# A change to a kernel

A Trainium2 kernel in Tile for eight cores. Each change is traced through the code before it is run; then its result is given, and at the end why.

## The inputs

From the reference program:

~~~python
D_MODEL = 2048
BATCH = 1
SEQ = 256
DEPTH = 2
N_META = 16
GRID_W = 64
GLA_HEADS = 4
GLA_DK = 128
GLA_DV = 256
GLA_RANK = 16
GLA_TAU = 16.0
GLA_CHUNK = 64
NA_HEADS = 16
NA_DH = 64
NA_WIN_H = 8
NA_WIN_W = 16
NA_QB = 16
NA_KB = 32
D_FF = 4 * D_MODEL
DEEPNORM_ALPHA = (2 * DEPTH) ** 0.25
DEEPNORM_BETA = (8 * DEPTH) ** -0.25
LN_EPS = 1e-5
MIX_WIDTH = GLA_HEADS * GLA_DV + NA_HEADS * NA_DH
PROJ_SIZES = (GLA_HEADS * GLA_DK, GLA_HEADS * GLA_DK, GLA_HEADS * GLA_DV, GLA_HEADS * GLA_DV,
              2 * GLA_RANK, NA_HEADS * NA_DH, NA_HEADS * NA_DH, NA_HEADS * NA_DH)
kernel_name = "hybrid_gla_natten_deepnorm_encoder"
_drawn_inputs = setup_float32
def setup_float32(seed: int = 0) -> dict:
    key = jax.random.key(0)
    ks = jax.random.split(key, 14)
    nrm = jax.random.normal
    f32 = jnp.float32
    p_total = sum(PROJ_SIZES)
    return {
        "x": nrm(ks[0], (BATCH, SEQ, D_MODEL), f32),
        "meta": nrm(ks[1], (N_META, D_MODEL), f32),
        "w_in": nrm(ks[2], (DEPTH, D_MODEL, p_total), f32) * D_MODEL ** -0.5,
        "gla_w_up": nrm(ks[3], (DEPTH, 2, GLA_RANK, GLA_HEADS * GLA_DK), f32) * GLA_RANK ** -0.5,
        "gla_b_up": 0.1 * nrm(ks[4], (DEPTH, 2, GLA_HEADS * GLA_DK), f32),
        "gla_norm_w": 1.0 + 0.02 * nrm(ks[5], (DEPTH, GLA_DV), f32),
        "na_rel_bias": 0.1 * nrm(ks[6], (DEPTH, NA_HEADS, 2 * NA_WIN_H - 1, 2 * NA_WIN_W - 1), f32),
        "w_out": nrm(ks[7], (DEPTH, MIX_WIDTH, D_MODEL), f32) * (MIX_WIDTH ** -0.5 * DEEPNORM_BETA),
        "ln1_w": 1.0 + 0.02 * nrm(ks[8], (DEPTH, D_MODEL), f32),
        "ln1_b": 0.02 * nrm(ks[9], (DEPTH, D_MODEL), f32),
        "w_ff1": nrm(ks[10], (DEPTH, D_MODEL, D_FF), f32) * D_MODEL ** -0.5,
        "w_ff2": nrm(ks[11], (DEPTH, D_FF, D_MODEL), f32) * (D_FF ** -0.5 * DEEPNORM_BETA),
        "ln2_w": 1.0 + 0.02 * nrm(ks[12], (DEPTH, D_MODEL), f32),
        "ln2_b": 0.02 * nrm(ks[13], (DEPTH, D_MODEL), f32),
    }
def setup_float32(seed=0):
    import zlib
    import numpy as np
    out = dict(_drawn_inputs(seed))
    spreads = {}
    factors = {'gla_b_up': 6.293, 'gla_norm_w': 8.0, 'na_rel_bias': 8.0}
    for name, (base, spread) in spreads.items():
        noise = np.random.default_rng([zlib.crc32(name.encode()), seed]).standard_normal(out[name].shape)
        drawn = base * np.exp(spread * noise) if base else spread * noise
        out[name] = __import__('jax').numpy.asarray(drawn.astype(out[name].dtype))
    for name, factor in factors.items():
        out[name] = (out[name] * factor).astype(out[name].dtype)
    return out
def setup_inputs():
    return {k: jnp.asarray(v).astype(jnp.bfloat16) for k, v in setup_float32(0).items()}
~~~

## The kernel

This version passes the check below. Parts that the changes do not touch are left out, as marked.

~~~python
from concourse import mybir, bass
AX = ("core_a", "core_b", "hbm")
NC8 = 8
T = 272
TP = 274
NM = 16
D = 2048
KT = 16
DEPTH = 2
ALPHA = (2 * DEPTH) ** 0.25
EPS = 1e-5
NEG = -30000.0
LEVELS = [32, 64, 128, 256]
def input_shard_spec():
    return {
        "gla_w_up": (None, None, None, ("core_a", "core_b")),
        "gla_b_up": (None, None, ("core_a", "core_b")),
        "gla_norm_w": (None, "hbm"),
        "na_rel_bias": (None, AX, None, None),
        "w_out": (None, None, AX),
        "w_ff1": (None, None, AX),
        "w_ff2": (None, AX, None),
    }
def mk(ap, off, dims):
    return bass.AP(ap.tensor, ap.offset + off, [list(ap.ap[0])] + [list(d) for d in dims])
def kernel(tc, ins, outs):
    nc = tc.nc
    bf = mybir.dt.bfloat16
    f32 = mybir.dt.float32
    u16 = mybir.dt.uint16
    ACT = mybir.ActivationFunctionType
    OP = mybir.AluOpType
    AXX = mybir.AxisListType.X
    G = [list(range(NC8))]
    V, S, P, PE, SY = nc.vector, nc.scalar, nc.gpsimd, nc.tensor, nc.sync
    out = outs[0]
    with (
# ... lines 38 to 45 left out
        tc.tile_pool(name="dr", bufs=1, space=bass.MemoryType.DRAM) as drp,
    ):
# ... lines 48 to 54 left out
        prow = cp.tile([32, 128], bf, name="prow")
        lrow = cp.tile([128, 128], bf, name="lrow")
        wup = cp.tile([32, DEPTH, 2, 128], bf, name="wup")
        V.memset(prow[:], 0.0)
        V.memset(wup[:], 0.0)
        LN = ("ln1_w", "ln1_b", "ln2_w", "ln2_b")
        for i, n in enumerate(LN):
            S.dma_start(out=lrow[32 * i:32 * i + 32, :], in_=ins[n][:, :].rearrange("l (f p) -> (l f) p", p=128))
        S.dma_start(out=prow[16:18, :], in_=ins["gla_norm_w"][:, :])
        S.dma_start(out=prow[18:22, :], in_=ins["gla_b_up"][:, :, :].rearrange("l z p -> (l z) p"))
        for z in range(2):
            S.dma_start(out=wup[16 * z:16 * z + 16, :, z, :], in_=ins["gla_w_up"][:, z].rearrange("l r p -> r l p"))
        stage_x = ap.tile([128, 2, 8, T], bf, name="stage_x", tag="stage")
        xtok = stage_x[:].rearrange("p a b c -> p (a b c)")[:, 0:4096].rearrange("p (a d) -> p a d", a=2)
        mtok = wp.tile([16, D], bf, name="mtok", tag="s3")
        SY.dma_start(out=xtok[:, 0, :], in_=ins["x"][0, 0:128, :])
        SY.dma_start(out=xtok[:, 1, :], in_=ins["x"][0, 128:256, :])
        SY.dma_start(out=mtok[:], in_=ins["meta"][:, :])
        NCOL = 928
        SEG = {"lr": 0, "gq": 32, "gk": 160, "gv": 288, "nq": 416, "nk": 544, "nv": 672, "gr": 800}
        def gate(dma, inst):
            if inst is not None:
                tc.add_manual_dep(dma.ins, inst.ins.name, mybir.DependencyInfo(mybir.DependencyClass.Sync, mybir.DependencyReason.DATA), reason="pace")
        def chunks_win(l, slot_tag, halves):
            wt = wp.tile([128, KT, NCOL], bf, name=f"win{l}", tag=slot_tag)
            wsrc = ins["w_in"][l].rearrange("(kt p) c -> p kt c", p=128)
            col = {
                "lr": 3072, "gq": hd128, "gk": hd128 + 512, "gv": pid128 + 1024, "gr": pid128 + 2048,
                "nq": pid128 + 3104, "nk": pid128 + 4128, "nv": pid128 + 5152,
            }
            win[l] = wt
            todo = []
            for n in ORDER:
                w = 32 if n == "lr" else 128
                c = col[n]
                nh = 1 if n == "lr" else halves
                st = KT // nh
                for h in range(nh):
                    ks = slice(h * st, h * st + st)
                    src = wsrc[:, ks, c:c + w] if isinstance(c, int) else wsrc[:, ks, bass.ds(c, w)]
                    todo.append((wt[:, ks, SEG[n]:SEG[n] + w], src))
            return todo
        def chunks_wout(l):
            wt = wp.tile([128, KT, 256], bf, name=f"wout{l}", tag=f"wout{l}")
            wout[l] = wt
            src = ins["w_out"][l].rearrange("(kt p) c -> p kt c", p=128)
            return [(wt[:, k:k + 8, :], src[:, k:k + 8, :]) for k in range(0, KT, 8)]
        def chunks_ff1(l, tag):
            wt = wp.tile([128, KT, 1024], bf, name=f"ff1{l}", tag=tag)
            wff1[l] = wt
            src = ins["w_ff1"][l].rearrange("(kt p) c -> p kt c", p=128)
            return [(wt[:, k:k + 8, c:c + 256], src[:, k:k + 8, c:c + 256]) for c in range(0, 1024, 256) for k in (0, 8)]
        def chunks_ff2(l, tag):
            wt = wp.tile([128, 8, 2048], bf, name=f"ff2{l}", tag=tag)
            wff2[l] = wt
            src = ins["w_ff2"][l].rearrange("(kt p) c -> p kt c", p=128)
            return [(wt[:, k:k + 1, :], src[:, k:k + 1, :]) for k in range(8)]
        def pump(todo, n, inst=None):
            for _ in range(min(n, len(todo))):
                o, i = todo.pop(0)
                d = SY.dma_start(out=o, in_=i)
                gate(d, inst)
        win = [None, None]
        wout = [None, None]
        wff1 = [None, None]
        wff2 = [None, None]
        ORDER = ("lr", "gq", "gk", "nq", "nk", "gv", "nv", "gr")
        q_win0 = chunks_win(0, "s1", 1)
        pump(q_win0, 99)
        ident = cp.tile([128, 128], bf, name="ident")
        P.memset(ident[:], 1.0)
        P.affine_select(out=ident[:], in_=ident[:], pattern=[[1, 128]], compare_op=OP.is_equal, fill=0.0, base=0, channel_multiplier=-1)
        ones_b = cp.tile([128, 1], bf, name="ones_b")
        V.memset(ones_b[:], 1.0)
        lnc = cp.tile([8, 128], f32, name="lnc")
        V.memset(lnc[:], 1.0 / D)
        lnm = cp.tile([8, 128], f32, name="lnm")
        V.memset(lnm[:], -1.0 / D)
        epsc = cp.tile([128, 1], f32, name="epsc")
        V.memset(epsc[:], EPS)
        blk = ap.tile([8, 4, 128], f32, name="blk", tag="asb")
        P.memset(blk[:], 1.0 / 256)
        P.affine_select(out=blk[:], in_=blk[:], pattern=[[-2, 4], [0, 128]], compare_op=OP.is_ge, fill=0.0, base=0, channel_multiplier=1)
        P.affine_select(out=blk[:], in_=blk[:], pattern=[[2, 4], [0, 128]], compare_op=OP.is_ge, fill=0.0, base=1, channel_multiplier=-1)
        pairm = cp.tile([8, 128], f32, name="pairm")
        mdiag = cp.tile([128, 4, 128], bf, name="mdiag")
        P.memset(mdiag[:], 1.0)
        for i in range(4):
            v = mdiag[:, i, :].rearrange("p (b u) -> p b u", u=16)
            P.affine_select(out=v, in_=v, pattern=[[-16, 8], [0, 16]], compare_op=OP.is_ge, fill=0.0, base=0, channel_multiplier=1)
            P.affine_select(out=v, in_=v, pattern=[[16, 8], [0, 16]], compare_op=OP.is_ge, fill=0.0, base=15, channel_multiplier=-1)
            sg = 1 if i % 2 == 0 else -1
            P.affine_select(out=mdiag[:, i, :], in_=mdiag[:, i, :], pattern=[[sg, 128]], compare_op=OP.is_ge, fill=0.0, base=0, channel_multiplier=-sg)
        rsb = wp.tile([64, 28, 128], bf, name="rsb", tag="s2")
        V.memset(rsb[:], NEG)
        rb = ins["na_rel_bias"]
        for l in range(DEPTH):
            for h in range(2):
                src = rb[l, h, 4:11, :].partition_broadcast(64)
                P.dma_start(out=rsb[:, (2 * l + h) * 7:(2 * l + h) * 7 + 7, 48:79], in_=src)
        scr = drp.tile([64, 3584], bf, name="scr")
        P.dma_start(out=scr[:], in_=rsb[:].rearrange("c a b -> c (a b)"))
        bt = cp.tile([128, 4, 6, 64], bf, name="bt")
        for half in range(2):
            for lh in range(4):
                base = scr[:]
                src = bass.AP(base.tensor, base.offset + lh * 896 + (1 - half) * 128 + 63, [[3583, 64], [128, 6], [1, 64]])
                P.dma_start(out=bt[64 * half:64 * half + 64, lh, :, :], in_=src)
        wmask = cp.tile([128, 64], bf, name="wmask")
        P.memset(wmask[:], 0.0)
        for half in range(2):
            pr = slice(64 * half, 64 * half + 64)
            P.affine_select(out=wmask[pr, 0:48], in_=wmask[pr, 0:48], pattern=[[1, 48]], compare_op=OP.is_ge, fill=NEG, base=8, channel_multiplier=-1)
            P.affine_select(out=wmask[pr, 16:64], in_=wmask[pr, 16:64], pattern=[[-1, 48]], compare_op=OP.is_ge, fill=NEG, base=7 - 16, channel_multiplier=1)
        btv = bt[:].rearrange("p a b c -> p (a b) c")
        P.tensor_tensor(out=btv, in0=btv, in1=mk(wmask[:], 0, [[0, 24], [1, 64]]), op=OP.add)
        k0 = cp.tile([128, 2, T], bf, name="k0")
        q0 = cp.tile([128, 2, T], bf, name="q0")
        P.memset(k0[:], 0.0)
        P.memset(q0[:], 0.0)
        td = cp.tile([128, 4, 128], bf, name="td")
        tt = cp.tile([16, 2, 16], bf, name="tt")
        P.memset(td[:], 0.0)
        P.memset(tt[:], 0.0)
        C = cp.tile([128, 2 * (T + 1)], f32, name="C")
        V.memset(C[:], 0.0)
        ga = cp.tile([128, 5, 2, 17], f32, name="ga")
        V.memset(ga[:], 0.0)
        onesT = cp.tile([128, 1], f32, name="onesT")
        V.memset(onesT[:], 1.0)
        V.tensor_copy(pairm[:], blk[:, bass.ds(hd, 1), :].rearrange("p a b -> p (a b)"))
        def lncol(which, l, j):
            return pown[:, 2 * which + l, j:j + 1]
        hT = ap.tile([128, KT, TP], bf, name="hT")
        ex = ap.tile([128, 16, T], bf, name="ex", tag="ex")
        hown = ap.tile([128, 2, T], f32, name="hown")
        for g in range(0, KT, 3):
            n = min(3, KT - g)
            pt = pa.tile([128, 3, T], bf, name="pt", tag="pa")
# ... lines 194 to 202 left out
        pp = pa.tile([128, 32], bf, name="pp", tag="pa")
        PE.transpose(pp[:], prow[:], ident[0:32, 0:32])
        pcol = cp.tile([128, 32], f32, name="pcol")
        V.tensor_copy(pcol[:], pp[:])
        pl = pa.tile([128, 128], bf, name="pl", tag="pa")
        PE.transpose(pl[:], lrow[:], ident[:])
        wcol = cp.tile([128, 128], bf, name="wcol")
        V.tensor_copy(wcol[:], pl[:])
        pown = cp.tile([128, 8, 2], f32, name="pown")
        V.tensor_copy(pown[:], wcol[:].rearrange("p (a f) -> p a f", f=16)[:, :, bass.ds(pid2, 2)])
        id2 = cp.tile([2, 2], f32, name="id2")
        V.tensor_copy(id2[:], ident[0:2, 0:2])
        V.tensor_copy(hown[:], hT[:, bass.ds(pid2, 2), 0:T])
        q_out0 = chunks_wout(0)
        pump(q_out0, 99)
        q_ff10 = chunks_ff1(0, "s2")
        pump(q_ff10, 99)
        def allgather(dst, src, pattern="R p f -> S p R f"):
            with tc.collective(replica_groups=G, shared_outs=[dst], sems=1) as cc:
                (recv,) = cc.sems
                inc = cc.remote_dma_broadcast_einops(dst, src, remote_sem=recv, repeat=pattern)
                cc.wait_inc(recv, inc, acquire=[dst])
        def alltoall(dst, src):
            with tc.collective(replica_groups=G, shared_outs=[dst], sems=1) as cc:
                (recv,) = cc.sems
                inc = cc.remote_dma_broadcast_einops(dst, src, remote_sem=recv, rearrange="R p S f -> S p R f")
                cc.wait_inc(recv, inc, acquire=[dst])
        st_rx = ap.tile([8, 2, T], f32, name="st_rx")
        ss_rx = ap.tile([8, T], f32, name="ss_rx")
        def layernorm(z, which, l, lo):
            n = T - lo
            zb = t1.tile([128, 2, T], bf, name="zb", tag="zb")
            sq = t1.tile([128, 2, T], bf, name="sq", tag="sq")
            V.tensor_copy(zb[:, :, lo:], z[:, :, lo:])
            S.activation(out=sq[:, :, lo:], in_=z[:, :, lo:], func=ACT.Square)
            st = ap.tile([1, 2, T], f32, name="st", tag="lg")
            for i, src in enumerate((zb, sq)):
                ps = pa.tile([128, 512], f32, name="ps_st", tag="pa")
                for j in range(2):
                    PE.matmul(ps[0:1, 0:n], lhsT=ones_b[:], rhs=src[:, j, lo:], start=(j == 0), stop=(j == 1))
                V.tensor_copy(st[:, i, lo:], ps[0:1, 0:n])
            allgather(st_rx[:, :, lo:], st[:, :, lo:], "R p a f -> S (R p) a f")
            mu = pa.tile([128, 512], f32, name="mu", tag="pa")
            e2 = pa.tile([128, 512], f32, name="e2", tag="pa")
            PE.matmul(mu[:, 0:n], lhsT=lnc[:], rhs=st_rx[:, 0, lo:], start=True, stop=True)
            PE.matmul(e2[:, 0:n], lhsT=lnc[:], rhs=st_rx[:, 1, lo:], start=True, stop=True)
            msq = t1.tile([128, T], f32, name="msq", tag="rm")
            rstd = t1.tile([128, T], f32, name="rstd", tag="rstd")
            S.activation(out=msq[:, 0:n], in_=mu[:, 0:n], func=ACT.Square)
            V.scalar_tensor_tensor(out=rstd[:, 0:n], in0=e2[:, 0:n], scalar=EPS, in1=msq[:, 0:n], op0=OP.add, op1=OP.subtract)
            V.tensor_scalar(out=rstd[:, 0:n], in0=rstd[:, 0:n], scalar1=EPS, scalar2=None, op0=OP.max)
            S.activation(out=rstd[:, 0:n], in_=rstd[:, 0:n], func=ACT.Ln)
            S.activation(out=rstd[:, 0:n], in_=rstd[:, 0:n], func=ACT.Exp, scale=-0.5)
            zc = ap.tile([128, 2, T], f32, name="zc", tag="xg")
            for j in range(2):
                V.tensor_tensor(out=zc[:, j, 0:n], in0=z[:, j, lo:], in1=mu[:, 0:n], op=OP.subtract)
                V.tensor_tensor(out=zc[:, j, 0:n], in0=zc[:, j, 0:n], in1=rstd[:, 0:n], op=OP.mult)
                V.tensor_scalar(out=hown[:, j, lo:], in0=zc[:, j, 0:n], scalar1=lncol(2 * which, l, j), scalar2=lncol(2 * which + 1, l, j), op0=OP.mult, op1=OP.add)
            hb = t1.tile([128, 2, T], bf, name="hb", tag="zb")
            S.copy(hb[:, :, lo:], hown[:, :, lo:])
            dst8 = mk(hT[:], lo, [[2 * TP, 8], [TP, 2], [1, n]])
            allgather(dst8, hb[:, :, lo:], "R p j f -> S p R j f")
        negmu = ap.tile([128, T], f32, name="negmu")
        rstd_ = ap.tile([128, T], f32, name="rstd_")
        lnv = ap.tile([128, T], f32, name="lnv")
        def ln_send(z, j, which, l, lo):
            n = T - lo
            zw = tp.tile([128, T], bf, name="zw")
            S.activation(out=zw[:, 0:n], in_=z[:, j, lo:], func=ACT.Copy, scale=lncol(2 * which, l, j))
            allgather(mk(hT[:], j * TP + lo, [[2 * TP, 8], [1, n]]), zw[:, 0:n])
            if j == 0:
                stt["zb"] = t1.tile([128, 2, T], bf, name="zb", tag="zb")
                stt["sq"] = t1.tile([128, 2, T], bf, name="sq", tag="sq")
            V.tensor_copy(stt["zb"][:, j, lo:], z[:, j, lo:])
            S.activation(out=stt["sq"][:, j, lo:], in_=z[:, j, lo:], func=ACT.Square)
        stt = {}
        def ln_stats(z, which, l, lo, rows):
            n = T - lo
            st = ap.tile([1, 2, T], f32, name="st", tag="lg")
            for i, src in enumerate((stt["zb"], stt["sq"])):
                ps = pa.tile([128, 512], f32, name="ps_st", tag="pa")
                for j in range(2):
                    PE.matmul(ps[0:1, 0:n], lhsT=ones_b[:], rhs=src[:, j, lo:], start=(j == 0), stop=(j == 1))
                V.tensor_copy(st[:, i, lo:], ps[0:1, 0:n])
            allgather(st_rx[:, :, lo:], st[:, :, lo:], "R p a f -> S (R p) a f")
            mu = pa.tile([128, 512], f32, name="mu", tag="pa")
            e2 = pa.tile([128, 512], f32, name="e2", tag="pa")
            PE.matmul(mu[:, 0:n], lhsT=lnm[:], rhs=st_rx[:, 0, lo:], start=True, stop=True)
            PE.matmul(e2[:, 0:n], lhsT=lnc[:], rhs=st_rx[:, 1, lo:], start=True, stop=True)
            S.copy(negmu[:, lo:], mu[:, 0:n])
            msq = t1.tile([128, T], f32, name="msq", tag="rm")
            S.activation(out=msq[:, lo:], in_=mu[:, 0:n], func=ACT.Square)
            V.scalar_tensor_tensor(out=lnv[:, lo:], in0=e2[:, 0:n], scalar=EPS, in1=msq[:, lo:], op0=OP.add, op1=OP.subtract)
            V.tensor_scalar(out=lnv[:, lo:], in0=lnv[:, lo:], scalar1=EPS, scalar2=None, op0=OP.max)
            S.activation(out=lnv[:, lo:], in_=lnv[:, lo:], func=ACT.Ln)
            S.activation(out=rstd_[:, lo:], in_=lnv[:, lo:], func=ACT.Exp, scale=-0.5)
            mr = None
            if rows:
                sd = t1.tile([2, T], f32, name="sd", tag="rm")
                mr = cp.tile([2, T], bf, name="mr")
                S.activation(out=sd[:], in_=lnv[0:2, :], func=ACT.Exp, scale=0.5)
                V.tensor_scalar(out=sd[:], in0=sd[:], scalar1=id2[:, 1:2], scalar2=None, op0=OP.mult)
                V.scalar_tensor_tensor(out=mr[:], in0=negmu[0:2, :], scalar=id2[:, 0:1], in1=sd[:], op0=OP.mult, op1=OP.add)
            for j in range(2):
                P.tensor_tensor(out=hown[:, j, lo:], in0=z[:, j, lo:], in1=negmu[:, lo:], op=OP.add)
                P.tensor_tensor(out=hown[:, j, lo:], in0=hown[:, j, lo:], in1=rstd_[:, lo:], op=OP.mult)
                P.tensor_scalar(out=hown[:, j, lo:], in0=hown[:, j, lo:], scalar1=lncol(2 * which, l, j), scalar2=lncol(2 * which + 1, l, j), op0=OP.mult, op1=OP.add)
            return mr
        def set_wb(which, l):
            for i in range(2):
                c = (2 * which + i) * 32 + 16 * l
                V.tensor_copy(hT[:, :, T + i], wcol[:, c:c + 16])
        for l in range(DEPTH):
            last = l == DEPTH - 1
            lo = NM if last else 0
            nt = T - lo
            W = win[l]
            q_rest = []
            def proj(name, w=128):
                ps = pm.tile([128, 512], f32, name="ps_proj", tag="pm")
                for k in range(KT):
                    mm = PE.matmul(ps[0:w, 0:T], lhsT=W[:, k, SEG[name]:SEG[name] + w], rhs=hT[:, k, 0:T], start=(k == 0), stop=(l == 0 and k == KT - 1))
                    if l == 1 and k % 8 == 0:
                        if name == "lr" and k == 0:
                            pump(q_pre, 99, mm)
                            q_rest.extend(chunks_wout(1))
                            q_rest.extend(chunks_ff1(1, "s2"))
                        elif name not in ("gr",):
                            pump(q_rest, 1, mm)
                if l == 1:
                    PE.matmul(ps[0:w, 0:T], lhsT=cdr[:, SEG[name]:SEG[name] + w], rhs=mr[:], start=False, stop=True)
                return ps
            def evac(dst, ps, scale=1.0, w=128):
                if l == 0:
                    S.activation(out=dst, in_=ps[0:w, 0:T], func=ACT.Copy, scale=scale)
                elif scale == 1.0:
                    V.tensor_tensor(out=dst, in0=ps[0:w, 0:T], in1=rstd_[0:w, :], op=OP.mult)
                else:
                    V.scalar_tensor_tensor(out=dst, in0=ps[0:w, 0:T], scalar=scale, in1=rstd_[0:w, :], op0=OP.mult, op1=OP.mult)
            ps_lr = proj("lr", 32)
            lr = tp.tile([32, T], bf, name="lr")
            evac(lr[:], ps_lr, w=32)
            xg = ap.tile([128, 2, T], f32, name="xg", tag="xg")
            lg = ap.tile([128, 2, T], f32, name="lg", tag="lg")
            for z in range(2):
                psg = pa.tile([128, 512], f32, name="psg", tag="pa")
                PE.matmul(psg[:, 0:T], lhsT=wup[:, l, z, :], rhs=lr[:], start=True, stop=True)
                i = 18 + 2 * l + z
                V.tensor_scalar(out=xg[:, z, :], in0=psg[:, 0:T], scalar1=pcol[:, i:i + 1], scalar2=-159.0, op0=OP.add, op1=OP.max)
# ... lines 352 to 358 left out
            q2 = ap.tile([128, 2, T], bf, name="q2", tag="q2")
# ... lines 360 to 362 left out
            kk = ap.tile([128, T], bf, name="kk")
            evac(kk[:], ps_k)
            Ca = C[:]
            dg = tp.tile([128, 2, T], f32, name="arg", tag="arg")
            V.tensor_tensor(out=mk(dg[:], 0, [[T, 2], [16, 17], [1, 16]]), in0=mk(Ca, 1, [[T, 2], [16, 17], [1, 16]]), in1=mk(Ca, 8, [[273, 2], [16, 17], [0, 16]]), op=OP.subtract)
            E = ap.tile([128, 4, T], bf, name="E")
# ... lines 369 to 375 left out
            gx = tp.tile([128, 5, 2, 17], f32, name="gx")
            S.activation(out=gx[:], in_=ga[:], func=ACT.Abs)
            gb = tp.tile([128, 5, 2, 17], bf, name="gb")
            S.activation(out=gb[:], in_=gx[:], func=ACT.Exp, scale=-1.0 / 16)
            qd = ap.tile([128, 2, T], bf, name="qd")
            kd = ap.tile([128, 2, T], bf, name="kd")
            V.tensor_tensor(out=qd[:], in0=E[:, 0:2, :], in1=q2[:], op=OP.mult)
            V.tensor_tensor(out=kd[:], in0=E[:, 2:4, :], in1=mk(kk[:], 0, [[0, 2], [1, T]]), op=OP.mult)
            kt_ = ap.tile([128, 4, 2, T], bf, name="kt_", tag="u")
            qt_ = ap.tile([128, 4, 2, T], bf, name="qt_", tag="z")
            for li, SS in enumerate(LEVELS):
                H, nb, p16 = SS // 2, 256 // SS, SS // 16
                hb = p16 // 2
                for z in range(2):
                    for dst, src, late in (((kt_, kd, z == 1), (qt_, qd, z == 0)) if li else ((k0, kd, z == 1), (q0, qd, z == 0))):
                        o = H if late else 0
                        dd = [[SS, nb], [16, hb], [1, 16]]
                        V.tensor_tensor(out=mk(dst[:], (2 * max(li - 1, 0) + z) * T + o, dd), in0=mk(src[:], z * T + o, dd), in1=mk(gb[:], (2 * li + z) * 17 + (hb if late else 0), [[p16, nb], [1, hb], [0, 16]]), op=OP.mult)
            for z in range(2):
                for dst, src, late in ((kt_, kd, z == 1), (qt_, qd, z == 0)):
                    o, nb = (256, 1) if late else (0, 16)
                    dd = [[16, nb], [1, 16]]
                    V.tensor_tensor(out=mk(dst[:], (6 + z) * T + o, dd), in0=mk(src[:], z * T + o, dd), in1=mk(gb[:], (8 + z) * 17 + o // 16, [[1, nb], [0, 16]]), op=OP.mult)
            ps_nq = proj("nq")
            nq = ap.tile([128, T], bf, name="nq")
            evac(nq[:], ps_nq, 0.125)
            ps_nk = proj("nk")
            nk = ap.tile([128, T], bf, name="nk")
            evac(nk[:], ps_nk)
            npt = []
            for hh in range(2):
                pr = slice(64 * hh, 64 * hh + 64)
                ps4 = []
                for qt in range(2):
                    sp = pn.tile([128, 512], f32, name="sp", tag="pn")
                    PE.matmul(sp[:, 0:T], lhsT=nq[pr, 16 + 128 * qt:144 + 128 * qt], rhs=nk[pr, :], start=True, stop=False)
                    bsl = bt[:, 2 * l + hh, 2 - 2 * qt:6 - 2 * qt, :].rearrange("p a b -> p (a b)")
                    PE.matmul(sp[:, 16:T], lhsT=ident[:], rhs=bsl, start=False, stop=True)
                    nmx = tp.tile([128, 1], f32, name="nmx")
                    V.tensor_reduce(out=nmx[:], in_=sp[:, 0:T], axis=AXX, op=OP.max, negate=True)
                    pe_ = tp.tile([128, T], bf, name="pe_")
                    sm = tp.tile([128, 1], f32, name="sm")
# ... lines 418 to 421 left out
                if not last:
                    sp = pn.tile([128, 512], f32, name="sp", tag="pn")
                    PE.matmul(sp[0:16, 0:16], lhsT=nq[pr, 0:16], rhs=nk[pr, 0:16], start=True, stop=True)
                    nmx = tp.tile([128, 1], f32, name="nmx")
                    V.tensor_reduce(out=nmx[0:16], in_=sp[0:16, 0:16], axis=AXX, op=OP.max, negate=True)
                    pem = tp.tile([16, 16], bf, name="pem")
                    sm = tp.tile([128, 1], f32, name="sm")
# ... lines 429 to 431 left out
                pT = pn.tile([128, 3, T], bf, name="pT", tag="pn")
                for qt in range(2):
                    for i, (c0, cn) in enumerate(((16, 128), (144, 128), (0, 16))):
                        PE.transpose(pT[0:cn, i, 16 + 128 * qt:144 + 128 * qt], ps4[qt][:, c0:c0 + cn], ident[:])
                if not last:
                    PE.transpose(pT[0:16, 2, 0:16], pem[:], ident[0:16, 0:16])
                pts = tp.tile([128, 3, T], bf, name="pts")
                V.tensor_copy(pts[:, 0:2, 16:], pT[:, 0:2, 16:])
                S.copy(pts[0:16, 2, lo:], pT[0:16, 2, lo:])
                npt.append(pts)
            ps_v = proj("gv")
            vT = tp.tile([128, T], bf, name="vT")
            evac(vT[:], ps_v)
            pv = pa.tile([128, 3, 128], bf, name="pv", tag="pa")
            PE.transpose(pv[:, 0, :], vT[:, 0:128], ident[:])
            PE.transpose(pv[:, 1, :], vT[:, 128:256], ident[:])
            PE.transpose(pv[0:16, 2, :], vT[:, 256:272], ident[:])
            gvt = ap.tile([128, 3, 128], bf, name="gvt")
            V.tensor_copy(gvt[:, 0:2, :], pv[:, 0:2, :])
            V.tensor_copy(gvt[0:16, 2, :], pv[0:16, 2, :])
            ps_nv = proj("nv")
            nvT = tp.tile([128, T], bf, name="vT")
            evac(nvT[:], ps_nv)
            pv = pa.tile([128, 3, 128], bf, name="pv", tag="pa")
            PE.transpose(pv[:, 0, :], nvT[:, 16:144], ident[:])
            PE.transpose(pv[:, 1, :], nvT[:, 144:272], ident[:])
            PE.transpose(pv[0:16, 2, :], nvT[:, 0:16], ident[:])
            nvt = ap.tile([128, 3, 128], bf, name="nvt")
            V.tensor_copy(nvt[:, 0:2, :], pv[:, 0:2, :])
            V.tensor_copy(nvt[0:16, 2, :], pv[0:16, 2, :])
            ps_r = proj("gr")
            rm = t1.tile([128, T], f32, name="rm", tag="rm")
            rw = ap.tile([128, T], f32, name="rw")
            sr = ap.tile([128, T], f32, name="sr")
            rr = sr
            evac(rr[:], ps_r)
            V.tensor_scalar(out=rm[:], in0=rr[:], scalar1=-80.0, scalar2=None, op0=OP.max)
            S.activation(out=rw[:], in_=rr[:], func=ACT.Copy, scale=pcol[:, 16 + l:17 + l])
            S.activation(out=rm[:], in_=rm[:], func=ACT.Exp, scale=-1.0)
            S.activation(out=rm[:], in_=rm[:], func=ACT.Ln, bias=1.0)
            S.activation(out=rm[:], in_=rm[:], func=ACT.Exp, scale=-1.0)
            V.tensor_tensor(out=sr[:], in0=rw[:], in1=rm[:], op=OP.mult)
            FB = pa.tile([128, 4, 128], f32, name="FB", tag="pa")
            for s in range(2):
                for z in range(2):
                    PE.matmul(FB[:, 2 * s + z, :], lhsT=kd[:, z, 128 * s:128 * s + 128], rhs=qd[:, z, 128 * s:128 * s + 128], start=True, stop=True)
            V.copy_predicated(td[:], mdiag[:].bitcast(u16), FB[:])
            A = [pa.tile([128, 512], f32, name=f"A{i}", tag="pa") for i in range(3)]
            for s in range(2):
                o = 128 * s
                for z in range(2):
                    K_, Q_ = kt_[:, 1, z], qt_[:, 1, z]
                    ko, qo = (0, 64) if z == 0 else (64, 0)
                    PE.matmul(A[s][ko:ko + 64, o + qo:o + qo + 64], lhsT=K_[:, o + ko:o + ko + 64], rhs=Q_[:, o + qo:o + qo + 64], start=True, stop=True)
                    K_, Q_ = kt_[:, 0, z], qt_[:, 0, z]
                    for i in range(2):
                        ko, qo = (64 * i, 64 * i + 32) if z == 0 else (64 * i + 32, 64 * i)
                        PE.matmul(A[s][ko:ko + 32, o + qo:o + qo + 32], lhsT=K_[:, o + ko:o + ko + 32], rhs=Q_[:, o + qo:o + qo + 32], start=True, stop=True, tile_position=(0, ko))
                for i in range(4):
                    for z in range(2):
                        K_, Q_ = k0[:, z], q0[:, z]
# ... lines 493 to 501 left out
            asb = ap.tile([128, 3, T], bf, name="asb", tag="asb")
            S.copy(asb[:, 0, :], A[0][:, 0:T])
            V.tensor_copy(asb[:, 1, :], A[1][:, 0:T])
            S.copy(asb[0:16, 2, 0:256], A[2][0:16, 0:256])
            V.copy_predicated(tt[:], mdiag[0:16, 0:2, 0:16].bitcast(u16), A[2][0:16, 256:288].rearrange("p (a b) -> p a b", a=2))
            ps_o = pm.tile([128, 512], f32, name="ps_o", tag="pm")
            PE.matmul(ps_o[:, 0:T], lhsT=gvt[:, 0, :], rhs=asb[:, 0, :], start=True, stop=False)
            PE.matmul(ps_o[:, 0:T], lhsT=gvt[:, 1, :], rhs=asb[:, 1, :], start=False, stop=False)
            PE.matmul(ps_o[:, 0:256], lhsT=gvt[0:16, 2, :], rhs=asb[0:16, 2, 0:256], start=False, stop=False)
            for s in range(2):
                for z in range(2):
                    PE.matmul(ps_o[:, 128 * s:128 * s + 128], lhsT=gvt[:, s, :], rhs=td[:, 2 * s + z, :], start=False, stop=False)
            for z in range(2):
                PE.matmul(ps_o[:, 256:272], lhsT=gvt[0:16, 2, :], rhs=tt[:, z, :], start=False, stop=(z == 1))
            osb = ap.tile([128, T], f32, name="osb")
            osq = t1.tile([128, T], bf, name="osq", tag="sq")
            V.tensor_copy(osb[:], ps_o[:, 0:T])
            S.activation(out=osq[:], in_=ps_o[:, 0:T], func=ACT.Square)
            ps_s = pa.tile([128, 512], f32, name="ps_s", tag="pa")
            PE.matmul(ps_s[0:1, 0:T], lhsT=ones_b[:], rhs=osq[:], start=True, stop=True)
            sst = t1.tile([1, T], f32, name="sst", tag="sst")
            V.tensor_copy(sst[:], ps_s[0:1, 0:T])
            allgather(ss_rx[:], sst[:], "R p f -> S (R p) f")
            ynps = pm.tile([128, 512], f32, name="ynps", tag="pm")
            for hh in range(2):
                pr = slice(64 * hh, 64 * hh + 64)
                pts = npt[hh]
                PE.matmul(ynps[pr, lo:T], lhsT=nvt[0:16, 2, pr], rhs=pts[0:16, 2, lo:], start=True, stop=False)
                for i in range(2):
                    PE.matmul(ynps[pr, 16:T], lhsT=nvt[:, i, pr], rhs=pts[:, i, 16:], start=False, stop=(i == 1))
            yn = tp.tile([128, T], bf, name="yn")
            S.copy(yn[:, lo:], ynps[:, lo:T])
            allgather(ex[:, 8:16, lo:], yn[:, lo:])
            pump(q_rest, 99)
            ms = pa.tile([128, 512], f32, name="ms", tag="pa")
            PE.matmul(ms[:, 0:T], lhsT=pairm[:], rhs=ss_rx[:], start=True, stop=True)
            rs = t1.tile([128, T], f32, name="rs", tag="rstd")
            S.activation(out=rs[:], in_=ms[:, 0:T], func=ACT.Ln, bias=epsc[:])
            S.activation(out=rs[:], in_=rs[:], func=ACT.Exp, scale=-0.5)
            V.tensor_tensor(out=osb[:], in0=osb[:], in1=sr[:], op=OP.mult)
            yg = tp.tile([128, T], bf, name="yg")
            V.tensor_tensor(out=yg[:], in0=osb[:], in1=rs[:], op=OP.mult)
            allgather(ex[:, 0:8, lo:], yg[:, lo:])
            set_wb(0, l)
            z1 = ap.tile([128, 2, T], f32, name="z1", tag="z")
            for j in range(2):
                ps = pm.tile([128, 512], f32, name="ps_mix", tag="pm")
                for k in (*range(8, 16), *range(8)):
                    mm = PE.matmul(ps[:, 0:nt], lhsT=wout[l][:, k, 128 * j:128 * j + 128], rhs=ex[:, k, lo:], start=(k == 8), stop=(k == 7))
                    if l == 0 and j == 0 and k == 8:
                        q_pre = chunks_ff2(0, "s3")
                        pump(q_pre, 2, mm)
                V.scalar_tensor_tensor(out=z1[:, j, lo:], in0=hown[:, j, lo:], scalar=ALPHA, in1=ps[:, 0:nt], op0=OP.mult, op1=OP.add)
                ln_send(z1, j, 0, l, lo)
            ln_stats(z1, 0, l, lo, False)
            u = ap.tile([128, 8, T], bf, name="u", tag="u")
            for m in range(8):
                ps = pm.tile([128, 512], f32, name="ps_ff1", tag="pm")
                for k in range(KT):
                    mm = PE.matmul(ps[:, 0:nt + 2], lhsT=wff1[l][:, k, 128 * m:128 * m + 128], rhs=hT[:, k, lo:], start=(k == 0), stop=(k == KT - 1))
                    if k == 0:
                        if l == 0:
                            if m == 0:
                                q_pre.extend(chunks_win(1, "s1", 2))
                            pump(q_pre, 2 if m > 1 else 1, mm)
                        else:
                            if m == 0:
                                q_ff21 = chunks_ff2(1, "s3")
                            pump(q_ff21, 2 if m < 2 else 1, mm)
                cd = tp.tile([128, 2], f32, name="cd")
                V.tensor_copy(cd[:], ps[:, nt:nt + 2])
                rl = tp.tile([128, T], f32, name="rl", tag="arg")
                V.scalar_tensor_tensor(out=rl[:, 0:nt], in0=negmu[:, lo:], scalar=cd[:, 0:1], in1=ps[:, 0:nt], op0=OP.mult, op1=OP.add)
                V.tensor_tensor(out=rl[:, 0:nt], in0=rl[:, 0:nt], in1=rstd_[:, lo:], op=OP.mult)
                S.activation(out=rl[:, 0:nt], in_=rl[:, 0:nt], func=ACT.Relu, bias=cd[:, 1:2])
                S.activation(out=u[:, m, lo:], in_=rl[:, 0:nt], func=ACT.Square)
            stg = ap.tile([128, 2, 8, T], bf, name="stg", tag="stage")
            z2 = ap.tile([128, 2, T], f32, name="z2", tag="z")
            for j in range(2):
                for r in range(8):
                    ft = 2 * r + j
                    ps = pm.tile([128, 512], f32, name="ps_ff2", tag="pm")
                    for k in range(8):
                        mm = PE.matmul(ps[:, 0:nt], lhsT=wff2[l][:, k, 128 * ft:128 * ft + 128], rhs=u[:, k, lo:], start=(k == 0), stop=(k == 7))
                        if k == 0 and l == 0 and r < 5:
                            pump(q_pre, 1, mm)
                    if r % 2 == 0:
                        V.tensor_copy(stg[:, j, r, lo:], ps[:, 0:nt])
                    else:
                        S.copy(stg[:, j, r, lo:], ps[:, 0:nt])
                alltoall(ex[:, 8 * j:8 * j + 8, lo:], stg[:, j, :, lo:])
            mr = None
            for j in range(2):
                ps = pm.tile([128, 512], f32, name="ps_sum", tag="pm")
                for r in range(8):
                    PE.matmul(ps[:, 0:nt], lhsT=ident[:], rhs=ex[:, 8 * j + r, lo:], start=(r == 0), stop=(r == 7))
                V.scalar_tensor_tensor(out=z2[:, j, lo:], in0=hown[:, j, lo:], scalar=ALPHA, in1=ps[:, 0:nt], op0=OP.mult, op1=OP.add)
                if not last:
                    ln_send(z2, j, 1, l, lo)
            if last:
                layernorm(z2, 1, l, lo)
            else:
                mr = ln_stats(z2, 1, l, lo, True)
                cdr = cp.tile([2, NCOL], bf, name="cdr")
                for h in range(2):
                    ps = pm.tile([128, 512], f32, name="ps_cd", tag="pm")
                    for k in range(KT):
                        PE.matmul(ps[0:2, 0:464], lhsT=mk(wcol[:], 64 + 16 * l + k, [[32, 2]]), rhs=win[1][:, k, 464 * h:464 * h + 464], start=(k == 0), stop=(k == KT - 1))
                    V.tensor_copy(cdr[:, 464 * h:464 * h + 464], ps[0:2, 0:464])
        for qt in range(2):
            ob = ap.tile([128, D], bf, name="ob", tag="stage" if qt == 0 else "ex")
            for g in range(0, KT, 8):
                po = pa.tile([128, 8, 128], bf, name="po", tag="pa")
                for i in range(8):
                    PE.transpose(po[:, i, :], hT[:, g + i, 16 + 128 * qt:144 + 128 * qt], ident[:])
                if g == 0:
                    V.tensor_copy(ob[:, 0:1024], po[:].rearrange("p a b -> p (a b)"))
                else:
                    S.copy(ob[:, 1024:2048], po[:].rearrange("p a b -> p (a b)"))
            SY.dma_start(out=out[0, 128 * qt:128 * qt + 128, :], in_=ob[:])
~~~

## The check

Each version is built for the chip and then run in the instruction-level simulator with its race detector on. The run must end, and the outputs must be finite and agree with the reference within bounds. A version can fail by a data race, a semaphore race, a deadlock, NaN or inf, wrong values, a read of memory that it has not written, or a refusal by the build. The simulator fills memory that was never written with NaN and refuses most reads of bytes that still belong to an earlier tile. Tile gives a tile its slot at its first write; tiles of one tag take their slots in the order in which the code first writes them, while other ready work may be reordered; a deadlock over slots is found when the kernel is built. The race detector takes semaphore waits and drains, with what follows from them, as order. Queue order serves between TensorE's matmuls and transposes, except in the row-tile case below; on another engine it does not order a compute instruction's write after an earlier compute instruction's read, whatever the distance. It also counts as data races, when nothing orders them, two engines on one PSUM bank and 32-partition quadrant, reads included; two matmuls from different row tiles of one tiling mode into one bank and quadrant; and two Pool instructions in which different Q7 cores both read or both write the same 16 partitions, the cores being counted from each operand's start partition. A wait on an engine's compute instruction covers its earlier compute instructions. Most reads of SBUF or PSUM bytes last written under another tensor's name are refused, padding included.

## Change 1, to the kernel above

~~~diff
--- before.py
+++ after.py
@@ -120,7 +120,29 @@
         wff2 = [None, None]
         ORDER = ("lr", "gq", "gk", "nq", "nk", "gv", "nv", "gr")
         q_win0 = chunks_win(0, "s1", 1)
+        rsb = wp.tile([64, 28, 128], bf, name="rsb", tag="s2")
+        V.memset(rsb[:], NEG)
+        scr = [drp.tile([64, 1792], bf, name=f"scr{l}") for l in range(DEPTH)]
+        bt = cp.tile([128, 4, 6, 64], bf, name="bt")
+        def bias_rows(l, eng):
+            for h in range(2):
+                i = (2 * l + h) * 7
+                eng.dma_start(out=rsb[:, i:i + 7, 48:79], in_=ins["na_rel_bias"][l, h, 4:11, :].partition_broadcast(64))
+        def bias_scratch(l, eng):
+            eng.dma_start(out=scr[l][:], in_=rsb[:, 14 * l:14 * l + 14, :].rearrange("c a b -> c (a b)"))
+        def bias_skew(l, eng):
+            base = scr[l][:]
+            for half in range(2):
+                for h in range(2):
+                    src = bass.AP(base.tensor, base.offset + h * 896 + (1 - half) * 128 + 63, [[1791, 64], [128, 6], [1, 64]])
+                    eng.dma_start(out=bt[64 * half:64 * half + 64, 2 * l + h, :, :], in_=src)
+        bias_rows(0, SY)
+        pump(q_win0, 2)
+        bias_scratch(0, SY)
+        pump(q_win0, 2)
+        bias_skew(0, SY)
         pump(q_win0, 99)
+        bias_rows(1, SY)
         ident = cp.tile([128, 128], bf, name="ident")
         P.memset(ident[:], 1.0)
         P.affine_select(out=ident[:], in_=ident[:], pattern=[[1, 128]], compare_op=OP.is_equal, fill=0.0, base=0, channel_multiplier=-1)
@@ -145,29 +167,15 @@
             P.affine_select(out=v, in_=v, pattern=[[16, 8], [0, 16]], compare_op=OP.is_ge, fill=0.0, base=15, channel_multiplier=-1)
             sg = 1 if i % 2 == 0 else -1
             P.affine_select(out=mdiag[:, i, :], in_=mdiag[:, i, :], pattern=[[sg, 128]], compare_op=OP.is_ge, fill=0.0, base=0, channel_multiplier=-sg)
-        rsb = wp.tile([64, 28, 128], bf, name="rsb", tag="s2")
-        V.memset(rsb[:], NEG)
-        rb = ins["na_rel_bias"]
-        for l in range(DEPTH):
-            for h in range(2):
-                src = rb[l, h, 4:11, :].partition_broadcast(64)
-                P.dma_start(out=rsb[:, (2 * l + h) * 7:(2 * l + h) * 7 + 7, 48:79], in_=src)
-        scr = drp.tile([64, 3584], bf, name="scr")
-        P.dma_start(out=scr[:], in_=rsb[:].rearrange("c a b -> c (a b)"))
-        bt = cp.tile([128, 4, 6, 64], bf, name="bt")
-        for half in range(2):
-            for lh in range(4):
-                base = scr[:]
-                src = bass.AP(base.tensor, base.offset + lh * 896 + (1 - half) * 128 + 63, [[3583, 64], [128, 6], [1, 64]])
-                P.dma_start(out=bt[64 * half:64 * half + 64, lh, :, :], in_=src)
         wmask = cp.tile([128, 64], bf, name="wmask")
         P.memset(wmask[:], 0.0)
         for half in range(2):
             pr = slice(64 * half, 64 * half + 64)
             P.affine_select(out=wmask[pr, 0:48], in_=wmask[pr, 0:48], pattern=[[1, 48]], compare_op=OP.is_ge, fill=NEG, base=8, channel_multiplier=-1)
             P.affine_select(out=wmask[pr, 16:64], in_=wmask[pr, 16:64], pattern=[[-1, 48]], compare_op=OP.is_ge, fill=NEG, base=7 - 16, channel_multiplier=1)
-        btv = bt[:].rearrange("p a b c -> p (a b) c")
-        P.tensor_tensor(out=btv, in0=btv, in1=mk(wmask[:], 0, [[0, 24], [1, 64]]), op=OP.add)
+        for l in range(DEPTH):
+            btv = bt[:, 2 * l:2 * l + 2].rearrange("p a b c -> p (a b) c")
+            P.tensor_tensor(out=btv, in0=btv, in1=mk(wmask[:], 0, [[0, 12], [1, 64]]), op=OP.add)
         k0 = cp.tile([128, 2, T], bf, name="k0")
         q0 = cp.tile([128, 2, T], bf, name="q0")
         P.memset(k0[:], 0.0)
@@ -216,6 +224,10 @@
         q_out0 = chunks_wout(0)
         pump(q_out0, 99)
         q_ff10 = chunks_ff1(0, "s2")
+        pump(q_ff10, 2)
+        bias_scratch(1, SY)
+        pump(q_ff10, 3)
+        bias_skew(1, SY)
         pump(q_ff10, 99)
         def allgather(dst, src, pattern="R p f -> S p R f"):
             with tc.collective(replica_groups=G, shared_outs=[dst], sems=1) as cc:
@@ -330,7 +342,7 @@
                         elif name not in ("gr",):
                             pump(q_rest, 1, mm)
                 if l == 1:
-                    PE.matmul(ps[0:w, 0:T], lhsT=cdr[:, SEG[name]:SEG[name] + w], rhs=mr[:], start=False, stop=True)
+                    PE.matmul(ps[0:w, 0:T], lhsT=cdr[:, ORDER.index(name), 0:w], rhs=mr[:], start=False, stop=True)
                 return ps
             def evac(dst, ps, scale=1.0, w=128):
                 if l == 0:
@@ -390,12 +402,12 @@
                     for dst, src, late in (((kt_, kd, z == 1), (qt_, qd, z == 0)) if li else ((k0, kd, z == 1), (q0, qd, z == 0))):
                         o = H if late else 0
                         dd = [[SS, nb], [16, hb], [1, 16]]
-                        V.tensor_tensor(out=mk(dst[:], (2 * max(li - 1, 0) + z) * T + o, dd), in0=mk(src[:], z * T + o, dd), in1=mk(gb[:], (2 * li + z) * 17 + (hb if late else 0), [[p16, nb], [1, hb], [0, 16]]), op=OP.mult)
+                        (V if src is kd else P).tensor_tensor(out=mk(dst[:], (2 * max(li - 1, 0) + z) * T + o, dd), in0=mk(src[:], z * T + o, dd), in1=mk(gb[:], (2 * li + z) * 17 + (hb if late else 0), [[p16, nb], [1, hb], [0, 16]]), op=OP.mult)
             for z in range(2):
                 for dst, src, late in ((kt_, kd, z == 1), (qt_, qd, z == 0)):
                     o, nb = (256, 1) if late else (0, 16)
                     dd = [[16, nb], [1, 16]]
-                    V.tensor_tensor(out=mk(dst[:], (6 + z) * T + o, dd), in0=mk(src[:], z * T + o, dd), in1=mk(gb[:], (8 + z) * 17 + o // 16, [[1, nb], [0, 16]]), op=OP.mult)
+                    (V if src is kd else P).tensor_tensor(out=mk(dst[:], (6 + z) * T + o, dd), in0=mk(src[:], z * T + o, dd), in1=mk(gb[:], (8 + z) * 17 + o // 16, [[1, nb], [0, 16]]), op=OP.mult)
             ps_nq = proj("nq")
             nq = ap.tile([128, T], bf, name="nq")
             evac(nq[:], ps_nq, 0.125)
@@ -447,8 +459,8 @@
             PE.transpose(pv[:, 1, :], vT[:, 128:256], ident[:])
             PE.transpose(pv[0:16, 2, :], vT[:, 256:272], ident[:])
             gvt = ap.tile([128, 3, 128], bf, name="gvt")
-            V.tensor_copy(gvt[:, 0:2, :], pv[:, 0:2, :])
-            V.tensor_copy(gvt[0:16, 2, :], pv[0:16, 2, :])
+            S.copy(gvt[:, 0:2, :], pv[:, 0:2, :])
+            S.copy(gvt[0:16, 2, :], pv[0:16, 2, :])
             ps_nv = proj("nv")
             nvT = tp.tile([128, T], bf, name="vT")
             evac(nvT[:], ps_nv)
@@ -457,20 +469,20 @@
             PE.transpose(pv[:, 1, :], nvT[:, 144:272], ident[:])
             PE.transpose(pv[0:16, 2, :], nvT[:, 0:16], ident[:])
             nvt = ap.tile([128, 3, 128], bf, name="nvt")
-            V.tensor_copy(nvt[:, 0:2, :], pv[:, 0:2, :])
-            V.tensor_copy(nvt[0:16, 2, :], pv[0:16, 2, :])
+            S.copy(nvt[:, 0:2, :], pv[:, 0:2, :])
+            S.copy(nvt[0:16, 2, :], pv[0:16, 2, :])
             ps_r = proj("gr")
             rm = t1.tile([128, T], f32, name="rm", tag="rm")
             rw = ap.tile([128, T], f32, name="rw")
             sr = ap.tile([128, T], f32, name="sr")
             rr = sr
             evac(rr[:], ps_r)
-            V.tensor_scalar(out=rm[:], in0=rr[:], scalar1=-80.0, scalar2=None, op0=OP.max)
+            P.tensor_scalar(out=rm[:], in0=rr[:], scalar1=-80.0, scalar2=None, op0=OP.max)
             S.activation(out=rw[:], in_=rr[:], func=ACT.Copy, scale=pcol[:, 16 + l:17 + l])
             S.activation(out=rm[:], in_=rm[:], func=ACT.Exp, scale=-1.0)
             S.activation(out=rm[:], in_=rm[:], func=ACT.Ln, bias=1.0)
             S.activation(out=rm[:], in_=rm[:], func=ACT.Exp, scale=-1.0)
-            V.tensor_tensor(out=sr[:], in0=rw[:], in1=rm[:], op=OP.mult)
+            P.tensor_tensor(out=sr[:], in0=rw[:], in1=rm[:], op=OP.mult)
             FB = pa.tile([128, 4, 128], f32, name="FB", tag="pa")
             for s in range(2):
                 for z in range(2):
@@ -515,7 +527,6 @@
                 PE.matmul(ps_o[:, 256:272], lhsT=gvt[0:16, 2, :], rhs=tt[:, z, :], start=False, stop=(z == 1))
             osb = ap.tile([128, T], f32, name="osb")
             osq = t1.tile([128, T], bf, name="osq", tag="sq")
-            V.tensor_copy(osb[:], ps_o[:, 0:T])
             S.activation(out=osq[:], in_=ps_o[:, 0:T], func=ACT.Square)
             ps_s = pa.tile([128, 512], f32, name="ps_s", tag="pa")
             PE.matmul(ps_s[0:1, 0:T], lhsT=ones_b[:], rhs=osq[:], start=True, stop=True)
@@ -538,7 +549,7 @@
             rs = t1.tile([128, T], f32, name="rs", tag="rstd")
             S.activation(out=rs[:], in_=ms[:, 0:T], func=ACT.Ln, bias=epsc[:])
             S.activation(out=rs[:], in_=rs[:], func=ACT.Exp, scale=-0.5)
-            V.tensor_tensor(out=osb[:], in0=osb[:], in1=sr[:], op=OP.mult)
+            V.tensor_tensor(out=osb[:], in0=ps_o[:, 0:T], in1=sr[:], op=OP.mult)
             yg = tp.tile([128, T], bf, name="yg")
             V.tensor_tensor(out=yg[:], in0=osb[:], in1=rs[:], op=OP.mult)
             allgather(ex[:, 0:8, lo:], yg[:, lo:])
@@ -563,11 +574,11 @@
                         if l == 0:
                             if m == 0:
                                 q_pre.extend(chunks_win(1, "s1", 2))
-                            pump(q_pre, 2 if m > 1 else 1, mm)
+                            pump(q_pre, 2 if m > 1 else 0, mm)
                         else:
                             if m == 0:
                                 q_ff21 = chunks_ff2(1, "s3")
-                            pump(q_ff21, 2 if m < 2 else 1, mm)
+                            pump(q_ff21, 2 if m > 1 else 0, mm)
                 cd = tp.tile([128, 2], f32, name="cd")
                 V.tensor_copy(cd[:], ps[:, nt:nt + 2])
                 rl = tp.tile([128, T], f32, name="rl", tag="arg")
@@ -583,7 +594,7 @@
                     ps = pm.tile([128, 512], f32, name="ps_ff2", tag="pm")
                     for k in range(8):
                         mm = PE.matmul(ps[:, 0:nt], lhsT=wff2[l][:, k, 128 * ft:128 * ft + 128], rhs=u[:, k, lo:], start=(k == 0), stop=(k == 7))
-                        if k == 0 and l == 0 and r < 5:
+                        if k == 0 and l == 0 and r < 5 - j:
                             pump(q_pre, 1, mm)
                     if r % 2 == 0:
                         V.tensor_copy(stg[:, j, r, lo:], ps[:, 0:nt])
@@ -591,6 +602,23 @@
                         S.copy(stg[:, j, r, lo:], ps[:, 0:nt])
                 alltoall(ex[:, 8 * j:8 * j + 8, lo:], stg[:, j, :, lo:])
             mr = None
+            if not last:
+                cdr = cp.tile([2, 8, 128], bf, name="cdr")
+                cdc = cp.tile([128, 16], bf, name="cdc")
+                pcd = pa.tile([128, 16], f32, name="pcd", tag="pa")
+                for ui, n in enumerate(ORDER):
+                    w = 32 if n == "lr" else 128
+                    for k in range(KT):
+                        PE.matmul(pcd[0:w, 2 * ui:2 * ui + 2], lhsT=win[1][:, k, SEG[n]:SEG[n] + w], rhs=mk(wcol[:], 64 + 16 * l + k, [[32, 2]]), start=(k == 0), stop=(k == KT - 1))
+                V.tensor_copy(cdc[0:32, 0:2], pcd[0:32, 0:2])
+                V.tensor_copy(cdc[:, 2:16], pcd[:, 2:16])
+                pcr = pa.tile([2, 8, 128], bf, name="pcr", tag="pa")
+                for ui, n in enumerate(ORDER):
+                    w = 32 if n == "lr" else 128
+                    PE.transpose(pcr[:, ui, 0:w], cdc[0:w, 2 * ui:2 * ui + 2], ident[0:w, 0:w])
+                V.tensor_copy(cdr[:, 0, 0:32], pcr[:, 0, 0:32])
+                V.tensor_copy(cdr[:, 1:4], pcr[:, 1:4])
+                S.copy(cdr[:, 4:8], pcr[:, 4:8])
             for j in range(2):
                 ps = pm.tile([128, 512], f32, name="ps_sum", tag="pm")
                 for r in range(8):
@@ -602,12 +630,6 @@
                 layernorm(z2, 1, l, lo)
             else:
                 mr = ln_stats(z2, 1, l, lo, True)
-                cdr = cp.tile([2, NCOL], bf, name="cdr")
-                for h in range(2):
-                    ps = pm.tile([128, 512], f32, name="ps_cd", tag="pm")
-                    for k in range(KT):
-                        PE.matmul(ps[0:2, 0:464], lhsT=mk(wcol[:], 64 + 16 * l + k, [[32, 2]]), rhs=win[1][:, k, 464 * h:464 * h + 464], start=(k == 0), stop=(k == KT - 1))
-                    V.tensor_copy(cdr[:, 464 * h:464 * h + 464], ps[0:2, 0:464])
         for qt in range(2):
             ob = ap.tile([128, D], bf, name="ob", tag="stage" if qt == 0 else "ex")
             for g in range(0, KT, 8):
~~~

### Trace

1. Hunks in order.
 - After `q_win0`: `rsb` (tag s2), two DRAM tiles `scr[l]` [64,1792], `bt`, and three helpers. Layer 0 rows, scratch and skew go on SY between `pump` calls, then `bias_rows(1, SY)`.
 - Constants: the old Pool-queue bias DMAs are removed. The mask add becomes two Pool adds, `bt[:, 2 * l:2 * l + 2]`, l = 0, 1.
 - After `chunks_ff1(0, "s2")`: pump 2, `bias_scratch(1, SY)`, pump 3, `bias_skew(1, SY)`, pump the rest.
 - `proj`: `cdr` indexed `[:, ORDER.index(name), 0:w]`.
 - Level scaling: the q side (`q0`, `qt_`) moves to Pool.
 - `gvt`, `nvt` copies move to ScalarE; `rm` max and the `sr` product move to Pool.
 - `osb`: the copy is removed, and the product reads `ps_o` directly.
 - Pump counts change in ff1 and ff2.
 - `cdr` is rebuilt through `pcd`, `cdc`, `pcr` (tag pa) before `ps_sum`; the old `ps_cd` block is removed.

2. Skew addresses. The source is `base.offset + h * 896 + (1 - half) * 128 + 63` with `[[1791, 64], [128, 6], [1, 64]]`. Row c, block a, column w reads column h·896 + (1−half)·128 + 63 − c + 128a + w of row c. First: half=1, h=0, c=0 starts at 63. At c=63 it starts at 0. Largest: half=0, h=1, c=0, a=5, w=63 gives 896+128+63+640+63 = 1790, below 1792. Flat maximum is 63·1791+1790 = 114623, below 114688. Seven rows of 128 are 896, so h strides match `14 * l`. The layout equals the old one, and the addresses are right.

3. SY legality. These are plain bf16 copies with no cast, transpose or accumulate, so an HWDGE queue may issue them. `bias_rows` needs 64·7 short runs, far below 65,535 per engine. The repeated source is a broadcast, which is allowed.

4. Who writes `bt` before the mask adds? Program order of its accesses:
 - `bias_skew(0, SY)` after the second `pump(q_win0, 2)`: for half 0,1 and h 0,1 writes `bt[64*half:..., h]`, so lh 0 and 1 on all 128 partitions.
 - `bias_rows(1, SY)`: writes `rsb` rows 14 to 27 only, not `bt`.
 - mask add l=0: `btv = bt[:, 0:2]`, written. Sound.
 - mask add l=1: `btv = bt[:, 2:4]`, `in0=btv`. The only writer of lh 2 and 3 is `bias_skew(1, SY)`, where `2 * l + h` is 2 or 3.
 - `bias_skew(1, SY)` is called after `pump(q_ff10, 3)`, far below, after the `hown` copy.

5. Could ordering by dependency rescue step 4? Tile derives its dependencies from traced access order. At the l=1 add there is no earlier write to `bt[:, 2:4]`, so there is no read-after-write edge. The later skew DMA instead gets write-after-read and write-after-write edges on the add, so it must follow it. The reverse order is excluded. Could an earlier statement fill the bytes? The removed code wrote all four lh before its single add; the new code has no memset of `bt`. So the Pool add reads 2·6·64 = 768 bf16 per partition never written under `bt`.

6. What follows from it: memory there holds the NaN fill, and the add writes NaN back. Then the layer 1 skew overwrites it with finite bias that carries no `wmask`. Layer 1 attention would then see NEG only from the `rsb` pattern, not the clamped window edges: wrong values later, if the run went that far. The unwritten read comes first.

7. Slot s2: does ff1's first write, two chunks before `bias_scratch(1, SY)` reads `rsb`, deadlock? `wp`'s buffer count is in left-out lines. With one slot, ff1 waits for `rsb`'s release, which waits on scratch(1). Scratch(1) depends only on the memset and `bias_rows(1)`, with no gate, so it is ready work that may be placed ahead. The printed lines show no cycle.

8. Pump counts. Layer 0: ff2 has 8 chunks, 2 pumped, 6 left; win1 adds 1+7·2 = 15, total 21. ff1 m=2..7 pumps 12, leaving 9. ff2 stage: j=0 r<5 gives 5, j=1 r<4 gives 4, leaving 0. So `win[1]` is complete before `pcd` reads it, and `wff2` is complete at m=4. Layer 1: 8 chunks at 2 each for m=2..5. Exact.

9. `cdr`. `pcd` groups run one after another in one bank: each `start` clears written-bits, not the data of finished groups, as the Trainium skill's PSUM page states. Only rows 0:32 of columns 0:2 are written for "lr" and only those are copied. `pcr` is 8·128·2 = 2048 bytes, one bank, bf16 from bf16, with aligned even runs. Copies read `pcr[:, 0, 0:32]` and rows 1 to 7, all written. The V and S reads of that bank are serialized by Tile. The `ORDER` index matches. Correct.

10. Pool moves. `q0`, `qt_`, `qd`, `gb`, `rr`, `rm`, `rw`, `sr` are SBUF, so the rule that Pool cannot touch PSUM is kept; every operand starts at partition 0, so cores match. `osb` takes one PSUM input, `ps_o`, which is legal for VectorE; its product needs only `sr`, so `ps_o`'s slot frees without waiting on `ynps`.

11. Weighing. The l=1 mask add's read of `bt[:, 2:4]` precedes its only writer in code and, by the resulting edges, on every schedule. The slot order in step 7 is only a possibility. NaN on the way and missing masking are consequences of the same read. The forecast is failure by a read of memory never written, met at the second Pool add.

Verdict before the run: it reads memory that it has not written, or goes out of bounds (chance of passing: 3 in 100).

### Result

The version read memory that it had not written, or went out of bounds.

~~~text
concourse.bass_interp.WorkerFailure: Worker process crashed during simulation: 1 (exit code 1), 2 (exit code 1), 3 (exit code 1), 4 (exit code 1), 5 (exit code 1), 6 (exit code 1), 7 (exit code 1), 8 (exit code 1)
Worker 1 raised RuntimeError: Attempt to read data for sbuf tensor bt_148 (id: 13) accessed memory that's uninitialized
(The other workers' errors are in this exception's `raised`, and on stderr.)
~~~

## Trying a fix

Step 4 found it: `bt_148` is `bt`, and the unwritten bytes are the `bt[:, 2:4]` that the l=1 mask add reads before `bias_skew(1, SY)` writes them. That add has to follow this skew in code; the l=0 add stays.

~~~diff
--- before.py
+++ after.py
@@ -174,7 +174,8 @@
             P.affine_select(out=wmask[pr, 0:48], in_=wmask[pr, 0:48], pattern=[[1, 48]], compare_op=OP.is_ge, fill=NEG, base=8, channel_multiplier=-1)
             P.affine_select(out=wmask[pr, 16:64], in_=wmask[pr, 16:64], pattern=[[-1, 48]], compare_op=OP.is_ge, fill=NEG, base=7 - 16, channel_multiplier=1)
-        for l in range(DEPTH):
+        def bias_mask(l):
             btv = bt[:, 2 * l:2 * l + 2].rearrange("p a b c -> p (a b) c")
             P.tensor_tensor(out=btv, in0=btv, in1=mk(wmask[:], 0, [[0, 12], [1, 64]]), op=OP.add)
+        bias_mask(0)
         k0 = cp.tile([128, 2, T], bf, name="k0")
         q0 = cp.tile([128, 2, T], bf, name="q0")
@@ -229,4 +230,5 @@
         pump(q_ff10, 3)
         bias_skew(1, SY)
+        bias_mask(1)
         pump(q_ff10, 99)
         def allgather(dst, src, pattern="R p f -> S p R f"):
~~~

Each add now follows the skew that fills its half, so all 768 elements per partition are written and masked before attention reads them. No tile or byte is added. The Pool add waits for SY DMAs that depend on no collective, and the s2 order already passed the build. The remaining risk is a fault behind the first one, in the rebuilt `cdr`, the Pool scaling or the direct read of `ps_o`; the recount found none. Chance of passing: 88 in 100.

The patched version passed the check.

The run confirms that the late l=1 add closes the fault, and that the s2 order and the rest of the change pass with it; no hunk was tested alone, and the patched version was not run on a chip. It cures the fault and gives up nothing of the change: only that add moves. Moving `bias_scratch(1, SY)` and `bias_skew(1, SY)` ahead of the old loop would by the code also do (not run), but gives up their deferral.

## Why change 1 failed

Tile takes its dependencies from the order in which the code traces the accesses, so a read waits only for writes traced before it, and a write traced later is held behind the read. Before the change one add stood after all the skew DMAs, which had filled all four slices of `bt`.

By the code, a chip would be harmed too (not run): the later skew overwrites the add's result, so layer 1 attention would run without `wmask`.

The trace in hindsight. The forecast was right. Step 4 decided it by listing the writers of `bt` in order; step 5 closed the idea that the scheduler could reverse them. Step 7 rested on left-out lines, `wp`'s buffer count, and on possible early placement; the patched version keeps `bias_scratch(1, SY)` after two `q_ff10` chunks and passes, so that order does not deadlock. Step 6 holds too: by its `affine_select` bounds `wmask` is a window 16 columns wide, clamped at both edges, and layer 1 would lack it. The skew addresses in step 2 (1790, 114623) and the pump counts in step 8 (21, 12, 9, 0) recount correctly. No second fault was named, and none showed.

To carry over. When a one-time load is split per layer and half of it is moved later, check that every read of the late half, a read-modify-write included, is still traced after the load that fills it, since Tile orders by the traced sequence; a read or read-modify-write that covers both halves and stands before the late load must be moved behind it, whole or split with the late half's part moved, unless the load is moved ahead of it.
